# A change to a kernel

A Trainium2 kernel in raw Bass. Each change is traced through the code before it is run; then its result is given, and at the end why.

## The inputs

From the reference program:

~~~python
D_MODEL = 1024
BATCH = 1
SEQ = 512
DEPTH = 2
DEC_BATCH = 8
DEC_SEQ = 1
PAST_LEN = 4096
PAGE_SIZE = 128
N_BRANCH = 4
BR_WIDTH = D_MODEL // N_BRANCH
HEAD_DIM = 64
N_HEADS = BR_WIDTH // HEAD_DIM
RW_H = N_HEADS
RET_H = N_HEADS
GDN_H = N_HEADS
HG_H = N_HEADS
RW_LORA_W = D_MODEL // 16
RW_LORA_A = D_MODEL // 16
RW_LORA_G = D_MODEL // 8
RW_COLS = 3 * BR_WIDTH + RW_LORA_W + RW_LORA_A + RW_LORA_G
RW_GN_EPS = 64e-5
RET_COLS = 4 * BR_WIDTH
ROPE_BASE = 10000.0
GDN_CONV = 4
GDN_CONV_CH = 3 * BR_WIDTH
GDN_COLS = 4 * BR_WIDTH + 2 * GDN_H
HG_COLS = 4 * BR_WIDTH
GATE_COLS = N_BRANCH * D_MODEL
OFF_RET = RW_COLS
OFF_GDN = OFF_RET + RET_COLS
OFF_HG = OFF_GDN + GDN_COLS
OFF_GATE = OFF_HG + HG_COLS
IN_COLS = OFF_GATE + GATE_COLS
D_FF = ((8 * D_MODEL + 3 * 256 - 1) // (3 * 256)) * 256
CHUNK = 64
NORM_EPS = 1e-6
kernel_name = 'hybrid_rwkv7_retnet_gdn_hgrn2_step'
~~~

The reference program's inputs, by name, type and shape:

~~~text
x_prompt: float32 [1, 512, 1024]
x_sample: float32 [8, 1, 1024]
c_prompt: float32 [1, 1024]
c_sample: float32 [8, 1024]
state_rwkv: float32 [2, 8, 4, 64, 64]
state_rwkv_shift: float32 [2, 8, 1, 1024]
state_ret: float32 [2, 8, 4, 64, 64]
state_gdn: float32 [2, 8, 4, 64, 64]
state_gdn_conv: float32 [2, 8, 3, 768]
state_hgrn: float32 [2, 8, 4, 64, 64]
ada_w: float32 [2, 1024, 6144]
ada_b: float32 [2, 6144]
norm_mix_w: float32 [2, 1024]
w_in: float32 [2, 1024, 8200]
rw_mu: float32 [2, 1024]
rw_w0: float32 [2, 256]
rw_w2: float32 [2, 64, 256]
rw_a0: float32 [2, 256]
rw_a2: float32 [2, 64, 256]
rw_g2: float32 [2, 128, 256]
rw_k_k: float32 [2, 256]
rw_k_a: float32 [2, 256]
rw_r_k: float32 [2, 4, 64]
rw_ln_w: float32 [2, 256]
rw_ln_b: float32 [2, 256]
gdn_conv_w: float32 [2, 4, 768]
gdn_a_log: float32 [2, 4]
gdn_dt_bias: float32 [2, 4]
gdn_norm_w: float32 [2, 64]
hg_lb_logits: float32 [2, 256]
hg_norm_w: float32 [2, 256]
w_branch: float32 [2, 4, 256, 1024]
w_out: float32 [2, 1024, 1024]
norm_ffn_w: float32 [2, 1024]
w_gate_up: float32 [2, 1024, 5632]
w_down: float32 [2, 2816, 1024]
final_norm_w: float32 [1024]
~~~

## The kernel

This version passes the check below. Parts that the changes do not touch are left out, as marked.

~~~python
from contextlib import ExitStack
import numpy as np
import concourse.bass as bass
from concourse import mybir
F32 = mybir.dt.float32
F32R = mybir.dt.float32r
U8 = mybir.dt.uint8
ALU = mybir.AluOpType
ACT = mybir.ActivationFunctionType
AX_X = mybir.AxisListType.X
P128 = 128
D = 1024
KT = D // P128
SEQ, DEC = 512, 8
TT = SEQ + DEC
HALF = TT // 2
DEPTH = 2
# ... lines 18 to 24 left out
NMOD = 1 + DEC
RING = 4
LEVELS = 7
NSLOT = 8
HG, RW, GD, RT = range(4)
PLACE = {RW: 0, RT: 1, GD: 2, HG: 3}
NEXP = -float(np.exp(-0.5))
def columns(*named):
    at, out = 0, {}
    for name, n in named:
        out[name] = (at, n)
        at += n
    return out, at
PARAMS, NPARAM = columns(
# ... lines 39 to 41 left out
CONSTS, NCONST = columns(
    ("ident", 128), ("ones", 128), ("blocks", 128), ("rot", 128), ("row0", 128), ("row64", 128), ("incl", 128),
    ("strict", 128), ("i64", 64), ("sel", 256), ("ret_chunk", 8), ("ret_step", 16), ("eps", 1), ("gn_eps", 1),
    ("one", 1), ("zero", 1))
N_ROPE = 2 * TT
N_RET = 4 * CH + 2 * CH + 2 * CH
# ... lines 48 to 53 stand in the diff
PARTS = (("lo", "hi"), ("hi", "lo"), ("hi", "hi"))
PARTS_BESIDE = {HG: 4, RW: 2, GD: 0, RT: 2}
DIAGONAL = 5
BEFORE = {HG: [12, 8, 8, 8, 8], RW: [7, 11, 7, 12, 10, 10, 8, 8] + [5] * DIAGONAL,
          GD: [4, 4, 4, 4, 4, 6, 4, 4, 10, 8, 8, 4] + [5] * DIAGONAL,
          RT: [8, 4, 8]}
PAIR = {HG: [4] * (LEVELS + 1) + [4, 4], RW: [3, 3, 3, 3, 4, 4],
        GD: [4, 4, 3, 3, 4, 4], RT: [3, 3, 3]}
AFTER = {HG: [8, 4, 4, 4], RW: [8, 4, 4, 4, 4], GD: [8, 4, 4, 4], RT: [8, 4, 4, 4]}
IDLE = {n: BEFORE[n] + 2 * PAIR[n] + AFTER[n] for n in range(4)}
STAGES = {n: len(x) for n, x in IDLE.items()}
def plan_layer():
    def gates(n):
        return [("gate", n, m) for m in range(KT)]
    def project(n):
        return [("proj", n, m) for m in range(8)] + ([("beta", n, 0)] if n == GD else [])
    def with_modulation(n, tasks):
        m = N_ADA_FIRST + ADA_STEP * sum(PARTS_BESIDE[x] for x in range(n))
# ... lines 72 to 78 stand in the diff
    beside = {HG: project(RW), RW: gates(HG) + project(GD), GD: gates(RW) + project(RT), RT: gates(GD)}
    beside = {n: with_modulation(n, tasks) for n, tasks in beside.items()}
    plan = project(HG)
    for n in (HG, RW, GD, RT):
        tasks, stages, given, idle = beside[n], STAGES[n], 0, 0
        for i in range(stages):
            plan.append(("mix", n, i))
            idle += IDLE[n][i]
            now = int(len(tasks) * idle / sum(IDLE[n][:-1]) + 1e-9)
            plan += tasks[given:now]
# ... lines 89 to 107 stand in the diff
    def next(self, sem):
        self.n[sem.num] = self.n.get(sem.num, 0) + 1
        return self.n[sem.num]
def build(nc, xt, wall, wbranch, wsmall, params, lora, cond, consts, masks, rope, rettab, logits, fnorm, shift,
          convst, states, y_out, pst_out, sst_out, shift_out, conv_out, xsave):
    plan = plan_layer()
    ctx = ExitStack()
    with ctx:
        def sb(name, shape, dt=F32):
            return ctx.enter_context(nc.sbuf_tensor(name, shape, dt))
        n_ring, n_h, n_pj = RING * 8 * P128, KT * TT, 2 * 8 * TT
# ... lines 119 to 122 left out
        def placed(name, at, shape, dt=F32):
            return nc.alloc_sbuf_tensor_at(name, shape, dt, offset=region_base + 4 * at)
        ring = placed("ring", 0, [P128, RING, 8, P128])
        ring_lo = placed("ring_lo", 0, [P128, RING, 8, P128], F32R)
# ... lines 127 to 135 left out
        assert (2 * FT + 2) * TT <= n_arena + n_pj
        H_hi = sb("H_hi", [P128, KT, TT], F32R)
        w_hi = sb("w_hi", [P128, 2, 8, P128], F32R)
# ... lines 139 to 150 left out
        CS = sb("CS", [P128, (KT - 1) * NMOD + QUARTER])
        CSK = CS[:, 0:KT * NMOD].rearrange("p (k n) -> p k n", k=KT)
        PICK = sb("PICK", [P128, NMOD])
        MOD = sb("MOD", [P128, N_ADA, NMOD])
# ... lines 155 to 159 left out
        SHO = sb("SHO", [P128, 8, NMOD])
        CVI = sb("CVI", [P128, 6, 3, DEC])
        CVO = sb("CVO", [P128, 6, 3, NMOD])
# ... lines 163 to 174 left out
        WK = arena[:, 0:at_tok].rearrange("p (w t i) -> p w t i", w=NSLOT, t=2)
# ... lines 176 to 196 left out
        H_parts, MG_parts, AF_parts = ({"hi": a, "lo": b} for a, b in ((H_hi, H_lo), (MG_hi, MG_lo), (AF_hi, AF_lo)))
# ... lines 198 to 205 left out
        def half_of(lv):
            return slice(256 * (lv % 2), 256 * (lv % 2) + 256)
# ... lines 208 to 223 left out
        def di(i):
            return DI[:, i, :].rearrange("p (t b) -> p t b", t=2)
        def dib(i):
            return DI[:, i, :].unsqueeze(2).to_broadcast([P128, 16, HD])
        INV, INVT = (WK[:, 7].rearrange("p t i -> p (t i)")[:, a:a + 512].rearrange("p (u i) -> p u i", i=BLK)
                     for a in (0, 512))
# ... lines 230 to 235 stand in the diff
        def pj(n, j):
            return PJ[:, n % 2, 2 * j:2 * j + 2, :]
        layer_sems = {}
        for name in ["weights_used", "wb_loaded0", "wb_loaded1", "gemm_done", "evac0", "evac1", "gate_used", "gate_ready",
                     "mix_done_v", "mix_done_a", "operands_v", "operands_a", "for_scalar", "for_vector",
                     "vector_step", "scalar_step", "small_loaded", "state_free", "state_loaded", "store_ready",
                     "stored", "rope_loaded", "branch_ready", "x_ready", "rows_stored", "rows_ready",
                     "hi_made", "pool_step", "parts_ready", "beta_split", "x_saved"] + [f"x_loaded{i}" for i in range(KT // 2)
                     ] + [f"ring{i}" for i in range(RING)]:
            layer_sems[name] = ctx.enter_context(nc.semaphore(name))
        s = layer_sems
        weights_used, wb_loaded = s["weights_used"], [s["wb_loaded0"], s["wb_loaded1"]]
        gemm_done, evac = s["gemm_done"], [s["evac0"], s["evac1"]]
# ... lines 249 to 257 left out
        hi_made, pool_step, parts_ready, beta_split = s["hi_made"], s["pool_step"], s["parts_ready"], s["beta_split"]
        x_saved, x_loaded = s["x_saved"], [s[f"x_loaded{i}"] for i in range(KT // 2)]
        ring_full = [s[f"ring{i}"] for i in range(RING)]
        nums = sorted(x.num for x in s.values())
        assert nums == list(range(nums[0], nums[0] + len(nums)))
# ... lines 263 to 268 left out
        CG = WK[:, 1, 0, 0:KT * NMOD].rearrange("p (k n) -> p k n", k=KT)
        CI = WK[:, 2, 0, 0:KT * NMOD].rearrange("p (k n) -> p k n", k=KT)
        top, total = WK[:, 0, 0, 8:10], WK[:, 0, 0, 24:26]
        MKF = SCF[:, 0:(LEVELS + 1) * P128].rearrange("p (l i) -> p l i", l=LEVELS + 1)
        with nc.Block() as blk:
            @blk.sync
            def _(sp):
                for dst, src in ((X[:, :, :], xt), (CN[:, :], consts), (MKF, masks), (CI, cond),
                                 (LG, logits), (FN[:, :], fnorm)):
                    sp.dma_start(dst, src).then_inc(init_loaded, 16)
                sp.wait_ge(init_loaded, 96)
            @blk.vector
            def _(dve):
                count = Count()
                def step(ins):
                    ins.then_inc(init_step, 1)
                    dve.wait_ge(init_step, count.next(init_step))
# ... lines 286 to 290 left out
                for l in range(DEPTH):
                    step(dve.tensor_tensor(LE[:, l, :], LG[:, l, :], top, ALU.subtract))
                dve.wait_ge(init_act, 2)
                step(dve.tensor_copy(total, LE[:, 0, :]))
                for l in range(1, DEPTH):
                    step(dve.tensor_tensor(total, total, LE[:, l, :], ALU.add))
                step(dve.reciprocal(total, total))
                step(dve.memset(LB[:, 0, :], 0.0))
                step(dve.tensor_reduce(WK[:, 3, 0, 0:8].rearrange("p (h q) -> p q h", h=2),
                                       cst("ident").rearrange("p (q h x) -> p q h x", h=2, x=SBLK), AX_X, ALU.add))
                step(dve.tensor_reduce(HALVES[:, :], WK[:, 3, 0, 0:8].rearrange("p (h q) -> p h q", h=2), AX_X, ALU.add))
                for l in range(1, DEPTH):
                    step(dve.tensor_tensor(LE[:, l, :], LE[:, l, :], total, ALU.mult))
                    step(dve.tensor_tensor(LB[:, l, :], LB[:, l - 1, :], LE[:, l, :], ALU.add))
                step(dve.memset(CS[:, :], 0.0))
                step(dve.tensor_tensor(CSK, CI, CG, ALU.mult))
                step(dve.tensor_reduce(PICK[:, :], cst("ident").rearrange("p (c n) -> p n c", c=4)[:, 0:NMOD, :], AX_X, ALU.add))
            @blk.scalar
            def _(act):
# ... lines 310 to 314 left out
        with nc.Fori(0, DEPTH) as layer:
            blk_cm = nc.Block()
            blk = blk_cm.__enter__()
            def of_layer(x):
                return x[bass.ds(layer, 1)]
            last_use, wb_last, large_count, shared = [], [], 0, 0
            def within(n):
                return [(weights_used, shared + j + 1) for j in range(n)]
# ... lines 323 to 337 stand in the diff
                    large_count += 1
                    if m % 2:
                        wb_last.append(large_count)
            for _ in range(KT + 2 * FT):
                large_count += 1
                last_use.append((gemm_done, large_count))
            for i in range(FT):
                end = 8 * i + 8
                if end % FT:
                    shared += 1
                    last_use.append((weights_used, shared))
                else:
                    last_use.append((gemm_done, large_count + end // FT))
            splits = [(i, kind) for i, (kind, _) in enumerate(wall_tiles()) if kind != "ada"]
            consumer, at = [-1] * N_ADA_FIRST, []
            for x, (kind, n, m) in enumerate(plan):
# ... lines 354 to 363 stand in the diff
                products += 2 if kind == "gate" else kind != "mix"
                if kind == "gate" and n in (RW, GD):
# ... lines 366 to 372 stand in the diff
            def _(sp):
                for dst, src in ((PR[:, :], of_layer(params).rearrange("l p n -> (l p) n")),
                                 (LO[:, :, :], of_layer(lora).rearrange("l p k n -> (l p) k n")),
                                 (wsm[:, :, :], of_layer(wsmall).rearrange("l p k n -> (l p) k n")),
                                 (SHI[:, :, :], of_layer(shift).rearrange("l p k n -> (l p) k n")),
                                 (CVI[:, :, :, :], of_layer(convst).rearrange("l p k j n -> (l p) k j n"))):
# ... lines 379 to 388 stand in the diff
                    i += 1
                for kind, n, m in plan:
# ... lines 391 to 397 stand in the diff
                        load_tile(i)
                        i += 1
                    if kind == "gate" and m % 2:
                        if b >= 2:
                            sp.wait_ge(gemm_done, wb_last[b - 2])
                        sp.dma_start(WB[:, b % 2], wb_l[b]).then_inc(wb_loaded[b % 2], 16)
                        b += 1
                while i < N_WALL:
# ... lines 406 to 408 left out
            def _(pool):
                zero = cst("zero").unsqueeze(2).to_broadcast([P128, 8, P128])
                pool.wait_ge(small_loaded, 80)
                pool.tensor_tensor(wsm_hi[:, :, :], wsm[:, :, :], zero[:, :, 0:64], ALU.add).then_inc(beta_split, 1)
                pool.wait_ge(beta_split, 1)
                pool.tensor_tensor(wsm_lo[:, :, :], wsm[:, :, :], wsm_hi[:, :, :].bitcast(F32), ALU.subtract
                                   ).then_inc(beta_split, 1)
# ... lines 416 to 422 stand in the diff
                    wait_for_tile(pool, j)
                    hi = w_hi[:, j % 2]
                    if j in on_scalar:
# ... lines 426 to 435 stand in the diff
                used = [0, 0]
                def operands(most=FILL, sem=operands_v):
                    fill(most)
                    pe.wait_ge(sem, count.next(sem))
# ... lines 440 to 447 stand in the diff
                    if g >= 2:
                        pe.wait_ge(evac[g % 2], g // 2)
                    return gm[:, g % 2]
                def split_tile():
# ... lines 452 to 458 stand in the diff
                            ins = pe.matmul(out[:, hf, 0:HALF], w[a][:, k, :], src[b][:, k, HALF * hf:HALF * (hf + 1)],
                                            start=first and a == "lo", stop=last and a == b)
                            if last and (a, b, hf) == ("hi", "hi", 1):
# ... lines 462 to 472 stand in the diff
                    yield from large(H_parts, {"hi": wsm_hi, "lo": wsm_lo}, 64)
                def gate(n, m):
                    yield from large(H_parts)
                    if m == 0:
                        pe.wait_ge(branch_ready, count.next(branch_ready))
                    if m % 2 == 0:
                        pe.wait_ge(wb_loaded[m // 2 % 2], 16 * (2 * n + m // 4 + 1))
                    out = bank()
                    for hf in range(2):
                        for k in range(2):
                            ins = pe.matmul(out[:, hf, 0:HALF], WB[:, m // 2 % 2, m % 2, k, :],
                                            Y[:, k, HALF * hf:HALF * (hf + 1)], start=k == 0, stop=k == 1)
# ... lines 485 to 508 stand in the diff
                current = [None]
                begun, finished, due = [0], [0], [0]
                may_begin, mixed = [False], set()
                products_of = [2 if x[0] == "gate" else 1 for x in tasks]
                def begin():
                    kind, n, m = tasks[begun[0]]
# ... lines 515 to 521 stand in the diff
                            and sum(products_of[:i + 1]) <= sum(products_of[:due[0]]) + 2)
                def fill(most=FILL):
                    for _ in range(most):
                        if current[0] is None and may_start():
                            begin()
                        if current[0] is None:
                            break
                        if next(current[0], "end") == "end":
                            current[0] = None
                            finished[0] += 1
                def finish():
# ... lines 533 to 535 left out
                    if current[0] is None:
                        begin()
                    for _ in current[0]:
# ... lines 539 to 541 left out
                def h_tile(k):
                    pe.wait_ge(operands_v, count.next(operands_v))
# ... lines 544 to 562 left out
                def scores(j, cp, kk, qq):
                    for t in range(2):
                        for ci in range(2):
                            for e in range(2):
                                c = slice(CH * (2 * cp + ci), CH * (2 * cp + ci + 1))
                                r = slice(HD * e, HD * (e + 1))
# ... lines 569 to 572 left out
                def diagonal_scores(kk, qq):
                    for t in range(2):
                        for c in range(NC):
                            for b in range(CH // BLK):
                                for e in range(2):
                                    s = slice(CH * c + BLK * b, CH * c + BLK * (b + 1))
                                    r = slice(HD * e, HD * (e + 1))
# ... lines 580 to 583 left out
                def inverse(cp):
                    def blocks():
                        for u in range(8):
                            for a in (0, 2 * BLK):
                                yield u, u // 2 * NC + 2 * cp + u % 2, slice(a, a + BLK), slice(a + BLK, a + 2 * BLK)
# ... lines 589 to 601 left out
                    top, low = slice(0, 2 * BLK), slice(2 * BLK, 4 * BLK)
# ... lines 603 to 612 left out
                def chunk(n, c, qin, ain):
                    cs = slice(CH * c, CH * (c + 1))
# ... lines 615 to 632 left out
                    if c % 2:
                        pe.wait_ge(operands_a, count.next(operands_a))
# ... lines 635 to 676 left out
                def hgrn():
# ... lines 678 to 682 left out
                    to_tokens(0, pj(HG, 2))
                    to_tokens(1, WK[:, 3]).then_inc(mix_done_v, 1)
                    yield
                    for cp in range(2):
                        for lv in range(LEVELS + 1):
                            operands()
                            if lv == 0:
                                scores(lv % 2, cp, pj(HG, 1), pj(HG, 0)).then_inc(mix_done_v, 1)
# ... lines 691 to 693 left out
                        for ci in range(2):
                            chunk(HG, 2 * cp + ci, WK[:, 2], None)
                            yield
                    yield from samples(HG)
                    yield from rms_out()
                def rwkv():
# ... lines 700 to 721 left out
                    for _ in range(DIAGONAL):
# ... lines 723 to 744 left out
                def gdn():
                    for _ in range(6):
                        yield
                    for _ in range(2):
# ... lines 749 to 770 left out
                    for t in range(2):
                        for e in range(2):
                            for b in range(CH // BLK):
                                s = slice(BLK * b, BLK * (b + 1))
# ... lines 775 to 778 left out
                    for _ in range(DIAGONAL):
# ... lines 780 to 811 left out
                        for ci in range(2):
                            chunk(RT, 2 * cp + ci, WK[:, 2], None)
                            yield
                    yield from samples(RT)
                    yield from rms_out()
                pe.wait_ge(small_loaded, 80)
# ... lines 818 to 824 stand in the diff
                mixers = {HG: hgrn(), RW: rwkv(), GD: gdn(), RT: retention()}
                for kind, n, m in plan[1:]:
                    if kind == "mix":
                        next(mixers[n])
                        if m == STAGES[n] - 1:
                            mixed.add(n)
                    else:
                        finish()
                for m in range(KT):
                    for _ in large(MG_parts, due=None if m else (lambda k: pe.wait_ge(x_ready, k + 1))):
                        pass
                pe.wait_ge(operands_v, count.next(operands_v))
                feature_sums()
                for m in range(2 * FT):
                    for _ in large(H_parts, due=None if m else h_tile):
                        pass
                pe.wait_ge(x_ready, KT + 1)
                i, w = 0, None
                for m in range(KT):
                    out = bank()
# ... lines 845 to 850 stand in the diff
                                                AF_parts[b][:, f, HALF * hf:HALF * (hf + 1)],
                                                start=f == 0 and a == "lo", stop=f == FT - 1 and a == b)
                        if f == FT - 1:
                            ins.then_inc(gemm_done, 1)
                        elif i % 8 == 7:
                            ins.then_inc(weights_used, 1)
                        i += 1
            @blk.scalar
            def _(act):
                count = Count()
                g = [0]
                def step(ins, sem=scalar_step):
                    ins.then_inc(sem, 1)
                    act.wait_ge(sem, count.next(sem))
                def from_vector():
                    act.wait_ge(for_scalar, count.next(for_scalar))
                def products():
                    act.wait_ge(mix_done_a, count.next(mix_done_a))
                def rsqrt(out, src, scale, eps, sem=for_vector):
                    step(act.activation(out, src, ACT.Ln, scale=scale, bias=cst(eps)))
                    step(act.activation(out, out, ACT.Exp, scale=-0.5), sem)
                def large_done(columns=HALF):
                    g[0] += 1
                    act.wait_ge(gemm_done, g[0])
# ... lines 875 to 883 stand in the diff
                def norm(sh):
                    from_vector()
                    step(act.activation(H_hi[:, :, SEQ:TT], H[:, :, SEQ:TT], ACT.Copy), for_vector)
                    for k in range(KT):
                        from_vector()
                        step(act.activation(H_hi[:, k, 0:SEQ], H[:, k, 0:SEQ], ACT.Identity,
                                            bias=MOD[:, sh + k, 0:1]), for_vector)
                def round_weights():
                    while rounded[0] < len(splits) and rounded[0] not in on_scalar:
                        rounded[0] += 1
                    j = rounded[0]
                    rounded[0] += 1
                    if j < len(splits):
                        wait_for_tile(act, j)
                        act.activation(w_hi[:, j % 2], ring[:, splits[j][0] % RING], ACT.Copy).then_inc(hi_made, 1)
                def load_states(n):
                    act.wait_ge(state_free, n + 1)
                    act.dma_start(SD, of_layer(states)[:, n].rearrange("l p b v -> (l p) b v")
                                  ).then_inc(state_loaded, 16)
                def samples(n):
                    step(act.activation(mark[:, :], cst("one")[0:4], ACT.Copy), for_vector)
                    yield
                    act.wait_ge(store_ready, n + 1)
                    act.dma_start(of_layer(sst_out)[:, n].rearrange("l p b v -> (l p) b v"), SD).then_inc(stored, 16)
                    for e in range(2):
                        r = slice(HD * e, HD * e + HD)
# ... lines 910 to 915 left out
                def take_chunk(c, out):
                    products()
                    step(act.activation(out[:, :, CH * c:CH * (c + 1)],
                                        mx[:, 2, 0:256].rearrange("p (t i) -> p t i", t=2), ACT.Copy), operands_a)
                def inverse():
                    products()
                    for a, sem in ((BLK, scalar_step), (3 * BLK, operands_a)):
                        r = slice(a, a + BLK)
                        step(act.activation(PRODUCT[r, :, 0:BLK], mx[r, 0, 0:8 * BLK].rearrange("p (u i) -> p u i", u=8),
                                            ACT.Copy), sem)
                    yield
                    products()
                    r = slice(2 * BLK, 4 * BLK)
                    step(act.activation(PRODUCT[r, :, :], mx[r, 3, :].rearrange("p (u i) -> p u i", u=8), ACT.Copy),
                         operands_a)
                    yield
                def rms_out(n):
# ... lines 933 to 935 left out
                    dst = pj(n, 3) if n == HG else WK[:, 2]
# ... lines 937 to 939 left out
                def hgrn():
                    load_states(HG)
                    x = pj(HG, 1)
                    act.wait_ge(evac[0], (g[0] + 1) // 2)
                    act.wait_ge(evac[1], g[0] // 2)
                    step(act.activation(WK[:, 0], pj(HG, 0), ACT.Sigmoid))
# ... lines 946 to 972 left out
                    yield from samples(HG)
                    yield from rms_out(HG)
                def rwkv():
# ... lines 976 to 978 left out
                    step(act.activation(MT, units(cst("zero").to_broadcast([P128, P128])), ACT.Copy))
# ... lines 980 to 991 left out
                    step(act.activation(q4(WK[:, 2]), quad, ACT.Copy), for_vector)
# ... lines 993 to 1002 left out
                    p = slice(0, SEQ)
# ... lines 1004 to 1008 left out
                    for _ in range(DIAGONAL):
# ... lines 1010 to 1025 left out
                def gdn():
# ... lines 1027 to 1031 left out
                    for f in range(6):
                        step(act.activation(WK[:, f // 2, f % 2, :], PJ[:, 0, f, :], ACT.Copy, scale=par("conv_w", 18 + f)),
                             for_vector)
                    for _ in range(5):
# ... lines 1036 to 1040 left out
                    for _ in range(2):
# ... lines 1042 to 1052 left out
                    p = slice(0, SEQ)
# ... lines 1054 to 1061 left out
                    for _ in range(DIAGONAL):
# ... lines 1063 to 1076 left out
                def retention():
                    load_states(RT)
                    for _ in range(3):
# ... lines 1080 to 1083 left out
                            take_chunk(2 * cp + ci, WK[:, 6])
                            yield
                    yield from samples(RT)
                    yield from rms_out(RT)
                act.wait_ge(small_loaded, 80)
                step(act.activation(NA[:, :], par("a_log")[0:4], ACT.Exp), for_vector)
# ... lines 1090 to 1096 stand in the diff
                mixers = {HG: hgrn(), RW: rwkv(), GD: gdn(), RT: retention()}
                for x, (kind, n, m) in enumerate(plan):
# ... lines 1099 to 1105 stand in the diff
                        src, done = large_done()
                        act.activation(h2(PJ[:, n % 2, m, :]), src, ACT.Copy).then_inc(done, 1)
                    elif kind == "beta":
                        src, done = large_done()
                        act.activation(h2(AB[:, :]), src[0:64], ACT.Copy).then_inc(done, 1)
                    else:
                        src, done = large_done()
# ... lines 1113 to 1115 left out
                        act.activation(h2(GT[:, :]), src, ACT.Sigmoid).then_inc(done, 1)
                        g[0] += 1
                        if n == RT and m:
                            step(act.activation(MG_hi[:, m - 1, :], MG[:, m - 1, :], ACT.Copy), for_vector)
# ... lines 1120 to 1122 left out
                step(act.activation(MG_hi[:, KT - 1, :], MG[:, KT - 1, :], ACT.Copy), for_vector)
# ... lines 1124 to 1136 left out
                def round_inner(f):
                    taken_by_vector(before_ffn + 2 * f + 2)
                    step(act.activation(AF_hi[:, f, :], AT[:, f % 2, :], ACT.Copy), for_vector)
                for f in range(FT):
                    src, _ = large_done()
# ... lines 1142 to 1150 left out
                for _ in range(len(splits) - rounded[0]):
# ... lines 1152 to 1155 left out
            def _(dve):
                count = Count()
                g = [0]
                tt, ts, stt = dve.tensor_tensor, dve.tensor_scalar, dve.scalar_tensor_tensor
                MUL, ADD, SUB = ALU.mult, ALU.add, ALU.subtract
                p = slice(0, SEQ)
                def step(ins, sem=vector_step):
                    ins.then_inc(sem, 1)
                    dve.wait_ge(sem, count.next(sem))
                def issue(ins, sem=vector_step):
                    ins.then_inc(sem, 1)
                    count.next(sem)
                def from_scalar():
                    dve.wait_ge(for_vector, count.next(for_vector))
                def products():
                    dve.wait_ge(mix_done_v, count.next(mix_done_v))
                def large_done():
                    g[0] += 1
                    dve.wait_ge(gemm_done, g[0])
# ... lines 1175 to 1178 left out
                def projected(n):
# ... lines 1180 to 1183 left out
                    step(dve.memset(S[:, :, :], 0.0), state_free if n in (HG, RT) else vector_step)
                def norm(w, sc, sh):
                    a = MOD[:, sc:sc + KT, :]
                    step(stt(a, a, 1.0, par(w, 0, KT).unsqueeze(2).to_broadcast([P128, KT, NMOD]), ADD, MUL))
# ... lines 1188 to 1201 left out
                def cumulate(out, src):
                    for t in range(2):
                        for c in range(NC):
                            cs = slice(CH * c, CH * (c + 1))
# ... lines 1206 to 1257 left out
                def inverse(n, cp):
# ... lines 1259 to 1262 left out
                    for b in range(CH // BLK):
                        r = slice(BLK * b, BLK * (b + 1))
# ... lines 1265 to 1268 left out
                    for a in (0, 2 * BLK):
                        r = slice(a, a + BLK)
                        issue(ts(MT[r, :, a + BLK:a + 2 * BLK], mx[r, 1, 0:8 * BLK].rearrange("p (u i) -> p u i", u=8),
                                 -1.0, None, MUL))
                    r = slice(BLK, 2 * BLK)
# ... lines 1274 to 1277 left out
                    top, low = slice(0, 2 * BLK), slice(2 * BLK, 4 * BLK)
# ... lines 1279 to 1331 left out
                def free_y():
                    dve.wait_ge(gemm_done, g[0])
                def rms_out(n, out, weight):
# ... lines 1335 to 1338 left out
                    if n != HG:
                        step(tt(pj(n, 3), pj(n, 3), WK[:, 2], MUL))
                    free_y()
                    if weight is None:
# ... lines 1343 to 1361 left out
                def hgrn():
                    q, k, v = pj(HG, 0), pj(HG, 1), pj(HG, 2)
                    projected(HG)
# ... lines 1365 to 1394 left out
                    for cp in range(2):
                        cs = slice(256 * cp, 256 * (cp + 1))
# ... lines 1397 to 1411 left out
                        for ci in range(2):
                            chunk(HG, 2 * cp + ci)
                            yield
                    yield from samples(HG, WK[:, 3])
                    yield from rms_out(HG, WK[:, 3], "hg_norm")
# ... lines 1417 to 1632 left out
                def modulation(m0, n=ADA_STEP):
                    src, done = large_done()
                    taken(tt(MOD[:, m0:m0 + n, :], src[:, 0, 0:n * NMOD].rearrange("p (m n) -> p m n", n=NMOD),
                             par("ada_b", m0, n).unsqueeze(2).to_broadcast([P128, n, NMOD]), ADD), done)
# ... lines 1637 to 1639 left out
                def residual(m, at):
                    src, done = large_done()
                    x = X[:, m, :]
                    step(ts(h2(WR), src, MOD[:, at + m, 0:1], None, MUL))
                    step(tt(WR[:, SEQ:TT], src[:, 1, HALF - DEC:HALF], MOD[:, at + m, 1:], MUL))
                    taken(tt(x, x, WR, ADD), done)
# ... lines 1646 to 1659 left out
                for kind, m in first_modulation():
                    if kind == "turn":
# ... lines 1662 to 1665 left out
                mixers = {HG: hgrn(), RW: rwkv(), GD: gdn(), RT: retention()}
                for kind, n, m in plan:
                    if kind == "mix":
                        next(mixers[n])
                    elif kind == "turn":
                        modulation(m)
                    elif kind in ("proj", "beta", "ada"):
                        g[0] += 1
                    else:
                        g[0] += 1
                        dve.wait_ge(evac[(g[0] - 1) % 2], (g[0] + 1) // 2)
                        src, done = large_done()
                        if n == HG:
                            dve.wait_ge(x_saved, 16)
                            taken(tt(h2(MG[:, m, :]), src, h2(GT[:, :]), MUL), done)
                            step(dve.tensor_copy(NA[:, :], NA[:, :]), gate_used)
                        else:
                            taken(tt(h2(GT[:, :]), src, h2(GT[:, :]), MUL), done)
# ... lines 1684 to 1703 left out
                for f in range(FT):
                    src, done = large_done()
                    dve.wait_ge(gate_ready, f + 1)
                    taken(tt(h2(AT[:, f % 2, :]), src, h2(GT[:, :]), MUL), done)
                    if f:
                        split_inner(f - 1, vector_step)
                    src, done = large_done()
                    taken(tt(h2(AT[:, f % 2, :]), src, h2(AT[:, f % 2, :]), MUL), done)
# ... lines 1712 to 1716 left out
        with nc.Block() as blk:
            @blk.vector
            def _(dve):
# ... lines 1720 to 1722 left out
                for i, half in enumerate((4, 2, 1)):
                    dve.tensor_tensor(H[:, 0:half, :], H[:, 0:half, :], H[:, half:2 * half, :], ALU.add
# ... lines 1725 to 1732 left out
            def _(pe):
# ... lines 1734 to 1739 left out
            def _(act):
# ... lines 1741 to 1747 left out
            def _(sp):
                sp.wait_ge(final_y, KT)
                sp.dma_start(y_out, H[:, :, :]).then_inc(y_stored, 16)
                sp.wait_ge(y_stored, 16)
# ... lines 1752 to 1806 left out
def kernel(**inputs):
# ... lines 1808 to 1813 left out
    off = {RW: 0, RT: rw_cols, GD: rw_cols + 4 * R, HG: rw_cols + 8 * R + 8}
    off_gate = off[HG] + 4 * R
# ... lines 1816 to 1822 left out
    ada = a["ada_w"].reshape(DEPTH, KT // 2, 2, P128, N_ADA // ADA_STEP, N_COND).transpose(0, 4, 1, 3, 2, 5)
    ada = ada.reshape(DEPTH, N_ADA, P128, 8, P128)
# ... lines 1825 to 1829 left out
    wall = np.empty((DEPTH, N_WALL, P128, 8, P128), f)
    for i, (kind, m) in enumerate(wall_tiles()):
        wall[:, i] = {"ada": lambda: ada[:, m], "proj": lambda: by_mixer[m // 8][:, m % 8],
                      "gate": lambda: gates[m // 8][:, m % 8], "out": lambda: w_out[:, m],
                      "gu": lambda: gu[:, m // 2 + FT * (m % 2)], "down": lambda: down[:, m]}[kind]()
    wbranch = np.empty((DEPTH, 16, P128, 2, 2, P128), f)
    for n in (HG, RW, GD, RT):
# ... lines 1837 to 1842 left out
    def put(name, x):
        at, n = PARAMS[name]
        params[:, :, at:at + n] = x.reshape(DEPTH, n, P128).transpose(0, 2, 1)
    for name, key in (("norm_mix", "norm_mix_w"), ("norm_ffn", "norm_ffn_w"), ("ada_b", "ada_b"), ("mu", "rw_mu"),
                      ("w0", "rw_w0"), ("a0", "rw_a0"), ("k_k", "rw_k_k"), ("k_a", "rw_k_a"), ("r_k", "rw_r_k"),
                      ("ln_w", "rw_ln_w"), ("ln_b", "rw_ln_b"), ("conv_w", "gdn_conv_w"), ("hg_norm", "hg_norm_w")):
        put(name, a[key])
    put("gdn_norm", np.tile(a["gdn_norm_w"], (1, 4)))
    for name, key in (("a_log", "gdn_a_log"), ("dt_bias", "gdn_dt_bias")):
        params[:, 0:4, PARAMS[name][0]] = a[key]
# ... lines 1853 to 1859 left out
    st = {RW: "state_rwkv", RT: "state_ret", GD: "state_gdn", HG: "state_hgrn"}
# ... lines 1861 to 1871 left out
        args.append(nc.dram_tensor(name, x.shape, mybir.dt.from_np(x.dtype), kind="ExternalInput").ap())
    outs = [("y", (P128, KT, TT)), ("pst", (DEPTH, 4, P128, 2, HD)), ("sst", (DEPTH, 4, P128, 16, HD)),
            ("shift_new", (DEPTH, P128, 8, NMOD)), ("conv_new", (DEPTH, P128, 6, 3, NMOD))]
    for name, shape in outs:
        args.append(nc.dram_tensor(name, shape, F32, kind="ExternalOutput").ap())
# ... lines 1877 to 1884 left out
    sh = r["shift_new"].transpose(0, 3, 2, 1).reshape(DEPTH, NMOD, 1, D)
    cv = r["conv_new"].transpose(0, 4, 3, 2, 1).reshape(DEPTH, NMOD, 3, 6 * P128)
    return (y[None, 0:SEQ], y[SEQ:, None], pst[RW], sh[:, 0:1], pst[RT], pst[GD], cv[:, 0:1], pst[HG],
            sst[RW], sh[:, 1:], sst[RT], sst[GD], cv[:, 1:], sst[HG])
~~~

## The check

Each version is built for the chip and then run in the instruction-level simulator with its race detector on. The run must end, and the outputs must be finite and agree with the reference within bounds. A version can fail by a data race, a semaphore race, a deadlock, NaN or inf, wrong values, a read of memory that it has not written, or a refusal by the build. The simulator fills memory that was never written with NaN and refuses most reads of bytes that still belong to an earlier tile.

## Change 1, to the kernel above

~~~diff
--- before.py
+++ after.py
@@ -48,6 +48,7 @@
 N_ADA = 6 * KT
 N_ADA_FIRST = 2 * KT
 ADA_STEP = 4
+ADA_TILES = ADA_STEP // 2
 N_COND = ADA_STEP * P128
 QUARTER = P128 // 4
 FILL, FILL_SHORT, FILL_CHUNK = 30, 0, 8
@@ -72,7 +73,7 @@
         first = len(tasks) - 2 * PARTS_BESIDE[n]
         out = tasks[:first]
         for i in range(first, len(tasks), 2):
-            out += [("ada", n, m), tasks[i], ("turn", n, m), tasks[i + 1]]
+            out += [("ada", n, m), tasks[i], ("ada", n, m + ADA_TILES), tasks[i + 1], ("turn", n, m)]
             m += ADA_STEP
         return out
     assert N_ADA_FIRST + sum(PARTS_BESIDE.values()) * ADA_STEP == N_ADA
@@ -89,19 +90,40 @@
             given = now
     return plan + gates(RT)
 def first_modulation():
-    pairs = [(m, m + ADA_STEP) for m in range(0, N_ADA_FIRST, 2 * ADA_STEP)]
-    return [(kind, m) for pair in pairs for kind in ("ada", "turn") for m in pair]
+    out = []
+    for m in range(0, N_ADA_FIRST, 2 * ADA_STEP):
+        out += [("ada", m + j) for j in range(0, 2 * ADA_STEP, ADA_TILES)]
+        out += [("turn", m), ("turn", m + ADA_STEP)]
+    return out
 def wall_tiles():
     tiles = [("ada", m) for m in range(N_ADA_FIRST)]
     for kind, n, m in plan_layer():
         if kind == "ada":
-            tiles += [("ada", m + j) for j in range(ADA_STEP)]
+            tiles += [("ada", m + j) for j in range(ADA_TILES)]
         if kind in ("proj", "gate"):
             tiles.append((kind, n * 8 + m))
     tiles += [("out", m) for m in range(KT)]
     tiles += [("gu", 2 * f + j) for f in range(FT) for j in range(2)]
     return tiles + [("down", i) for i in range(FT)]
 N_WALL = len(wall_tiles())
+def loads():
+    tiles = wall_tiles()
+    order = list(range(N_WALL))
+    for i in range(ADA_TILES, N_WALL):
+        if tiles[i][0] != "ada" and tiles[i - 1][0] == "ada":
+            at = order.index(i)
+            order[at - ADA_TILES:at + 1] = [i] + order[at - ADA_TILES:at]
+    slot, turn, previous = {}, {}, {}
+    held, times = [None] * RING, [0] * RING
+    for i in order:
+        r = min(range(RING), key=lambda r: -1 if held[r] is None else held[r])
+        assert held[r] is None or held[r] < i and all(x is not None for x in held)
+        slot[i], previous[i] = r, held[r]
+        held[r] = i
+        times[r] += 1
+        turn[i] = times[r]
+    return order, slot, turn, previous
+LOADS, SLOT, TURN, PREVIOUS = loads()
 class Count:
     def __init__(self):
         self.n = {}
@@ -230,6 +252,7 @@
         COLUMNS = {n: WK[:, w].rearrange("p t i -> p (t i)") for n, w in ((RW, 5), (GD, 4))}
         DECAY = WK[:, 2].rearrange("p t i -> p (t i)")[:, 0:512].rearrange("p (u i) -> p u i", i=BLK)
         ROWS, COLS = SCF[:, 0:1024], SCF[:, 1024:2048]
+        AD_FIRST = [room[:, j, 0:N_COND] for room in (WK[:, 6], WK[:, 7]) for j in range(2)]
         AD = {n: [room[:, j, 0:N_COND] for j in range(2)] for n, room in
               ((HG, WK[:, 7]), (RW, PJ[:, 1, 0:2]), (GD, PJ[:, 0, 4:6]), (RT, WK[:, 4]))}
         i64b = cst("i64").unsqueeze(1).to_broadcast([P128, 16, HD])
@@ -323,15 +346,15 @@
             for kind, _ in first_modulation():
                 large_count += 1
                 if kind == "ada":
-                    last_use += within(ADA_STEP - 1) + [(gemm_done, large_count)]
-                    shared += ADA_STEP - 1
+                    last_use += within(ADA_TILES - 1) + [(gemm_done, large_count)]
+                    shared += ADA_TILES - 1
             for kind, n, m in plan:
                 if kind == "mix":
                     continue
                 large_count += 1
                 if kind == "ada":
-                    last_use += within(ADA_STEP - 1)
-                    shared += ADA_STEP - 1
+                    last_use += within(ADA_TILES - 1)
+                    shared += ADA_TILES - 1
                 if kind not in ("beta", "turn"):
                     last_use.append((gemm_done, large_count))
                 if kind == "gate":
@@ -354,10 +377,15 @@
                 if kind in ("proj", "gate"):
                     at.append(x)
                 if kind in ("proj", "gate", "ada"):
-                    consumer += [x] * (ADA_STEP if kind == "ada" else 1)
+                    consumer += [x] * (ADA_TILES if kind == "ada" else 1)
             mixing = len(at)
+            room_after, latest = {}, -1
+            for i in LOADS:
+                if PREVIOUS[i] is not None and PREVIOUS[i] < len(consumer):
+                    latest = max(latest, consumer[PREVIOUS[i]])
+                room_after[i] = latest
             on_scalar = {j for j, (i, _) in enumerate(splits)
-                         if j >= mixing + 2 or (j >= 2 and consumer[i - RING] <= at[j - 2])}
+                         if j >= mixing + 2 or (j >= 2 and room_after[i] <= at[j - 2])}
             rounds_after = {at[j - 2]: j in on_scalar for j in range(2, mixing + 2)}
             products, pool_sums = len(first_modulation()), {}
             for x, (kind, n, m) in enumerate(plan):
@@ -366,7 +394,7 @@
                     pool_sums[at.index(x)] = (m, products)
             def wait_for_tile(engine, j):
                 i = splits[j][0]
-                engine.wait_ge(ring_full[i % RING], 16 * (i // RING + 1))
+                engine.wait_ge(ring_full[SLOT[i]], 16 * TURN[i])
                 if j >= 2:
                     engine.wait_ge(*last_use[splits[j - 2][0]])
             @blk.sync
@@ -379,10 +407,14 @@
                     sp.dma_start(dst, src).then_inc(small_loaded, 16)
                 wall_l = of_layer(wall).rearrange("l n p k m -> (l n) p k m")
                 wb_l = of_layer(wbranch).rearrange("l n p j k m -> (l n) p j k m")
+                loaded = [0]
                 def load_tile(i):
-                    if i >= RING:
-                        sp.wait_ge(*last_use[i - RING])
-                    sp.dma_start(ring[:, i % RING], wall_l[i]).then_inc(ring_full[i % RING], 16)
+                    while i in LOADS[loaded[0]:]:
+                        x = LOADS[loaded[0]]
+                        loaded[0] += 1
+                        if PREVIOUS[x] is not None:
+                            sp.wait_ge(*last_use[PREVIOUS[x]])
+                        sp.dma_start(ring[:, SLOT[x]], wall_l[x]).then_inc(ring_full[SLOT[x]], 16)
                 i, b = 0, 0
                 for _ in range(N_ADA_FIRST):
                     load_tile(i)
@@ -391,7 +423,7 @@
                     if kind == "proj" and (n, m) == (HG, 4):
                         sp.dma_start(xsave, X[:, :, :]).then_inc(x_saved, 16)
                     if kind == "ada":
-                        for _ in range(ADA_STEP):
+                        for _ in range(ADA_TILES):
                             load_tile(i)
                             i += 1
                     if kind in ("proj", "gate"):
@@ -416,7 +448,7 @@
                 scalar_made = 0
                 for j, (i, _) in enumerate(splits):
                     for jx in range(max(0, j - 2), j):
-                        if jx in pool_sums and (jx == j - 2 or i - RING < len(consumer) and consumer[i - RING] > at[jx]):
+                        if jx in pool_sums and (jx == j - 2 or room_after[i] > at[jx]):
                             m, product = pool_sums.pop(jx)
                             pool.wait_ge(evac[(product - 1) % 2], (product + 1) // 2)
                             pool.tensor_tensor(MG[:, m, :], MG[:, m, :], GT[:, :], ALU.add).then_inc(gate_used, 1)
@@ -426,10 +458,11 @@
                         scalar_made += 1
                         pool.wait_ge(hi_made, scalar_made)
                     else:
-                        pool.tensor_tensor(hi, ring[:, i % RING], zero, ALU.add).then_inc(pool_step, 1)
+                        pool.tensor_tensor(hi, ring[:, SLOT[i]], zero, ALU.add).then_inc(pool_step, 1)
                         pool.wait_ge(pool_step, j + 1 - scalar_made)
-                    pool.tensor_tensor(ring_lo[:, i % RING], ring[:, i % RING], hi.bitcast(F32), ALU.subtract
-                                       ).then_inc(parts_ready, 1)
+                    for k in (slice(0, 4), slice(4, 8)):
+                        pool.tensor_tensor(ring_lo[:, SLOT[i], k], ring[:, SLOT[i], k], hi[:, k].bitcast(F32), ALU.subtract
+                                           ).then_inc(parts_ready, 1)
             @blk.tensor
             def _(pe):
                 count = Count()
@@ -440,8 +473,8 @@
                 def ring_tile():
                     i = used[0]
                     used[0] += 1
-                    pe.wait_ge(ring_full[i % RING], 16 * (i // RING + 1))
-                    return ring[:, i % RING]
+                    pe.wait_ge(ring_full[SLOT[i]], 16 * TURN[i])
+                    return ring[:, SLOT[i]]
                 def bank():
                     g = used[1]
                     used[1] += 1
@@ -452,7 +485,9 @@
                     i = used[0]
                     used[0] += 1
                     pe.wait_ge(parts_ready, count.next(parts_ready))
-                    return {"hi": w_hi[:, (count.n[parts_ready.num] - 1) % 2], "lo": ring_lo[:, i % RING]}
+                    return {"hi": w_hi[:, (count.n[parts_ready.num] - 1) // 2 % 2], "lo": ring_lo[:, SLOT[i]]}
+                def second_half():
+                    pe.wait_ge(parts_ready, count.next(parts_ready))
                 def split_product(out, w, src, k, first, last):
                     for a, b in PARTS:
                         for hf in range(2):
@@ -462,11 +497,14 @@
                                 ins.then_inc(gemm_done, 1)
                             yield ins
                 def large(src, w=None, rows=P128, due=None):
+                    halved = w is None
                     w = w or split_tile()
                     out = bank()
                     for k in range(KT):
                         if due:
                             due(k)
+                        if halved and k == 4:
+                            second_half()
                         yield from split_product(out[0:rows], w, src, k, k == 0, k == KT - 1)
                 def beta():
                     pe.wait_ge(beta_split, 2)
@@ -485,24 +523,26 @@
                             if (hf, k) == (1, 1):
                                 ins.then_inc(gemm_done, 1)
                             yield
-                def ada():
+                def ada(m):
+                    k0 = KT // 2 * (m // ADA_TILES % 2)
                     out = bank()
-                    for k in range(0, KT, 2):
+                    for k in range(0, KT // 2, 2):
                         w = ring_tile().rearrange("p (j a) m -> p j (a m)", j=2)
                         for j in range(2):
                             c = (k + j) % 4 * QUARTER
-                            ins = pe.matmul(out[c:c + QUARTER, 0, :], CS[:, NMOD * (k + j):NMOD * (k + j) + QUARTER], w[:, j, :], start=k + j < 4,
-                                            stop=k + j >= KT - 4)
+                            ins = pe.matmul(out[c:c + QUARTER, 0, :], CS[:, NMOD * (k0 + k + j):NMOD * (k0 + k + j) + QUARTER], w[:, j, :], start=True,
+                                            stop=True)
                             if j:
-                                ins.then_inc(gemm_done if k + j == KT - 1 else weights_used, 1)
-                            yield
-                            yield
-                def turn(n, m):
+                                ins.then_inc(gemm_done if k + j == KT // 2 - 1 else weights_used, 1)
+                            yield
+                            yield
+                def turn(rooms, m):
                     out = bank()
                     for j in range(ADA_STEP):
-                        ins = pe.matmul(out[:, 0, NMOD * j:NMOD * (j + 1)],
-                                        AD[n][m // ADA_STEP % 2][:, P128 * j:P128 * (j + 1)],
-                                        PICK[:, :], start=True, stop=True)
+                        for h in range(2):
+                            ins = pe.matmul(out[:, 0, NMOD * j:NMOD * (j + 1)],
+                                            rooms[(m // ADA_TILES + h) % len(rooms)][:, P128 * j:P128 * (j + 1)],
+                                            PICK[:, :], start=h == 0, stop=h == 1)
                         yield
                     ins.then_inc(gemm_done, 1)
                 tasks = [x for x in plan if x[0] != "mix"]
@@ -515,7 +555,7 @@
                     begun[0] += 1
                     first = begun[0] == 1
                     current[0] = {"proj": lambda: large(H_parts, due=h_tile if first else None), "beta": beta,
-                                  "gate": lambda: gate(n, m), "ada": ada, "turn": lambda: turn(n, m)}[kind]()
+                                  "gate": lambda: gate(n, m), "ada": lambda: ada(m), "turn": lambda: turn(AD[n], m)}[kind]()
                 def may_start():
                     i = begun[0]
                     return (i < len(tasks) and may_begin[0] and (tasks[i][0] != "gate" or tasks[i][1] in mixed)
@@ -818,7 +858,7 @@
                 pe.wait_ge(operands_v, count.next(operands_v))
                 feature_sums()
                 for kind, m in first_modulation():
-                    for _ in ada() if kind == "ada" else turn(HG, m):
+                    for _ in ada(m) if kind == "ada" else turn(AD_FIRST, m):
                         pass
                 finish()
                 may_begin[0] = True
@@ -845,6 +885,8 @@
                     for f in range(FT):
                         if i % 8 == 0:
                             w = split_tile()
+                        if i % 8 == 4:
+                            second_half()
                         for a, b in PARTS:
                             for hf in range(2):
                                 ins = pe.matmul(out[:, hf, 0:HALF], w[a][:, i % 8, :],
@@ -875,9 +917,9 @@
                     return gm[:, (g[0] - 1) % 2, :, 0:columns], evac[(g[0] - 1) % 2]
                 def skip():
                     g[0] += 1
-                def take_modulation(n, m):
+                def take_modulation(rooms, m):
                     src, done = large_done(N_COND)
-                    act.activation(AD[n][m // ADA_STEP % 2], src[:, 0, :], ACT.Copy).then_inc(done, 1)
+                    act.activation(rooms[m // ADA_TILES % len(rooms)], src[:, 0, :], ACT.Copy).then_inc(done, 1)
                 def root_mean_square():
                     products()
                     rsqrt(h2(GT[:, :]), mx[:, 0:2, 0:HALF], 1.0 / D, "eps")
@@ -1090,7 +1132,7 @@
                 step(act.activation(H[:, 4:, :], X[:, 4:, :], ACT.Square), for_vector)
                 root_mean_square()
                 for kind, m in first_modulation():
-                    take_modulation(HG, m) if kind == "ada" else skip()
+                    take_modulation(AD_FIRST, m) if kind == "ada" else skip()
                 norm(0)
                 rounded = [0]
                 gates = 0
@@ -1099,7 +1141,7 @@
                     if kind == "mix":
                         next(mixers[n])
                     elif kind == "ada":
-                        take_modulation(n, m)
+                        take_modulation(AD[n], m)
                     elif kind == "turn":
                         skip()
                     elif kind == "proj":
~~~

### Trace

1. The hunks in order.
 - Constants: `ADA_TILES = 2`.
 - `with_modulation`: each pair of tasks now carries two "ada" (m, m+2), then one "turn".
 - `first_modulation`: four ada, then two turns; `wall_tiles` emits 2 tiles per ada.
 - `loads()`: new load order, with SLOT, TURN and PREVIOUS over RING = 4.
 - `AD_FIRST`: four rooms in WK 6 and WK 7.
 - `last_use`, `consumer`, `room_after`, `on_scalar`: accounting.
 - `wait_for_tile`, `load_tile`, Pool slots: new slot and turn; Pool's low part is split in two, with `parts_ready` +2 per tile.
 - PE: `split_tile`, `second_half`, `large`, `ada(m)`, `turn(rooms, m)`, down loop.
 - Scalar: `take_modulation(rooms, m)`.

2. Tile counts. N_ADA = 48 and N_ADA_FIRST = 16. First: m over 0 and 8, so ada 0,2,4,6, turns 0,4, then ada 8,10,12,14, turns 8,12. That is 8 ada × 2 tiles = 16, as `tiles = [("ada", m) for m in range(16)]`. In the plan, 8 parts × 2 ada × 2 tiles = 32. The sum is 48, so N_WALL is unchanged.

3. Data layout. The host's ada reshape gives (DEPTH, group, kpair, p, 2, N_COND), flattened to index m = 4·group + kpair. Ada m=0 reads tiles 0,1, k 0..3; m=2 reads tiles 2,3, k 4..7. `k0 = 4 * (m // 2 % 2)` gives 0 and 4. For N_ADA_FIRST + 4i the parity holds, since m starts at a multiple of 4. Closed.

4. PE ada: k in 0,2; j in 0,1; c = (k+j)%4·32 gives 0, 32, 64, 96. Each is `start=True, stop=True` in its own quadrant of one bank. The Trainium skill's PSUM page states that `first_mm` clears bank × written quadrants only, so the four do not disturb one another, and nothing accumulates. The stationary slice is `CS[:, 9*kk : 9*kk+32]`; its greatest end is 63+32 = 95, and CS has 7·9+32 = 95 columns. Rows 9..31 of a quadrant hold other k's products, as before, and PICK selects columns 0..8 of each quadrant. The output fills all 128 partitions.

5. Increments: j=1 at k=0 gives weights_used, at k=2 (k+j = 3 = KT//2−1) gemm_done. Accounting: `within(1) + [(gemm_done, large_count)]`, shared += 1. In the plan, `within(1)`, shared += 1, then the append for kinds other than beta/turn. Two entries per ada. These match. Generator yields: two per j, so 8 per ada.

6. Turn: for each j, h=0 `start=True`, h=1 `start=False`, into columns 9j..9j+8 of one bank. Group j+1's start clears bits of the whole bank after group j has closed both matmuls. No group is open across another. The rooms: m//2 % len. AD[n] with two rooms: m multiple of 4, m//2 even, so h gives rooms 0 and 1. Scalar writes `rooms[m // 2 % 2]`: m → 0, m+2 → 1. AD_FIRST: turn 0 uses rooms 0,1; turn 4 uses 2,3; turn 8: 8//2 = 4 → 0,1; turn 12 → 2,3. Scalar: ada 0,2,4,6 → 0,1,2,3. Matched.

7. What orders turn's read of AD after the scalar copy? `bank()` waits evac[g%2] ≥ g//2, covering product g−2. In the plan, order per part is ada(m) at g, task at g+1, ada(m+2) at g+2, task at g+3, turn at g+4. With non-gate tasks, turn's bank wait covers g+2, so ada(m+2) is evacuated, and ada(m) at g+2's wait. With gate tasks each takes two products: the second gate product is even later. Closed for the plan.
 In first_modulation: ada at g0..g0+3, turns at g0+4 and g0+5. Turn 0 (g=4) waits for evacuation of g=2, and reads products 0,1. Product 1 was waited at g=3. Turn 4 (g=5) waits for g=3, and reads products 2,3; product 2 was waited at g=4. For the second group, offset 6: g=6,7,8,9, turns 10, 11: even offset, same relation.

8. WAR on rooms. Scalar's copy of ada 8 (g=6) writes room 0, read by turn 0 (g=4). Scalar waits `gemm_done` ≥ 7, after turn 0's increment 5, and PE matmuls complete in order. In the plan, next part's ada(m+4) is at least the product after the turn, with the same wait. Closed.

9. Is AD's memory free in the plan at the new times? AD[HG] = WK[:,7], AD[RW] = PJ[:,1,0:2], AD[GD] = PJ[:,0,4:6], AD[RT] = WK[:,4]. The rooms are the same buffers; the first write of a part still comes before the same task, but the last turn now comes after the last task instead of before it. For each n the parts sit at the end of beside[n], and `now` uses `sum(IDLE[n][:-1])`, so all tasks are given by the stage before last. For HG, project(RW) tasks write PJ[:,1,...], not WK 7. For RW, beside is gates(HG)+project(GD), writing PJ[:,0]; room is PJ[:,1,0:2]. GD's: PARTS_BESIDE is 0. For RT: gates(GD).
 Could scalar's "ada" write land in PJ[:,1,0:2] while RW's mixer still uses it? The first ada comes at `first = len - 4`, as before with 2 parts. The second write position moved later, not earlier: formerly ada, task, turn, task per part, one ada writing room m//4%2; now room 1 is written in part one by ada(m+2), one task earlier than part two's ada. RW's count of list entries also changes from 4 to 5 per part, so placement in stages shifts: len(tasks) for RW = 8+9+... = 17 + 6 = 23 against 21 before. Positions of first ada: index 13, reached at fraction 14/23 against 14/21, that is earlier in stages.

10. Quantify. RW: BEFORE 8 entries [7,11,7,12,10,10,8,8] = 73, +25 = 98 (13 stages); 2·PAIR = 2·20 = 40 → 138 (25 stages); AFTER 8,4,4,4,4, less the last = 20 → 158. Fraction 14/23 = 0.609 → idle 96.2, reached at 98, stage 12 (index). Before: 14/21 = 0.667 → 105.3, reached at 107 or 108, stage 15. So scalar now writes PJ[:,1,0] after its mixer stage 12 rather than 15. Whether RW's pj 0 (its first j) is still read by the vector engine then? A hazard needs a reader of pj(RW,0) prompt columns between idle 98 and 107.

11. Narrowing it. The room is 512 of 520 columns, so decode columns survive. The passing version wrote all of `PJ[:, 1, 0, 0:512]` at 107, before pair cp=1 starts (118), so cp=1's columns of t=0 were already dead. A cp=0-only read at stages 13..15 could be exposed. Room 1 moves from about 138 (18/21) to 110 (16/23), again in the pairs. RT: first ada from 5/12·54 = 22.5 (stage 3) to 5/14·54 = 19.3 (idle 20, stage 2), just before its pairs. HG: room 0 stays at stage 0; room 1 moves from stage 4 to stage 2. The mixer bodies are left out, and no printed line reads these rooms there: `chunk` gets `WK[:, 2]` in HG and RT.

12. Load order. Tiles 0..13 go round the slots. Then 16 comes ahead of 14 and 15: held {12,13,10,11}, so 16 → slot 2 (previous 10), 14 → slot 3 (11), 15 → slot 0 (12), 17 → slot 1 (13), 18 → slot 3 (14). In the interleave T2 A0 A1 T5 A3 A4: T5 takes the slot of the tile before A0, A3 takes A0's, A4 takes A1's. Every previous tile is consumed without needing the waiting one, and `held[r] < i` holds. No cycle.

13. Does SP reach WB in time? For gates g4, g5 in RT, WB is issued after g5's call. Before it come A3 (previous A0) and A4 (previous A1), both used before g4. Gate g4's wait for `wb_loaded` is met.

14. Ring semaphores: the next turn on a slot is issued only after `last_use[PREVIOUS]`, so `16 * TURN` is met by one load's full count. No two loads in flight share a semaphore.

15. `parts_ready`: tile t gives 2t+1 and 2t+2. `split_tile` counts to 2t+1, index (2t)//2%2 = t%2, matching `w_hi[:, j % 2]`. `second_half` at k=4, and in the down loop at i%8 == 4, takes 2t+2. Beta passes w, so `halved` is False. The last matmul follows both halves, so gemm_done still frees the slot. Pool's second half touches k 4..7 while PE reads k 0..3: disjoint bytes. Both Pool operations read hi after the `hi_made` or `pool_step` wait.

16. Scalar rounding: `room_after[i]` is the running maximum of consumers of displaced tiles, which covers the in-order SP queue. The scalar rounds tile j only if that is ≤ at[j−2]. Pool's sum goes before the tile wait when `room_after[i] > at[jx]`. No wait circle.

17. AD_FIRST's WK 6 is new at layer start. Printed start-of-layer code uses X, H, GT, MOD and not WK 6; the block boundary separates the previous layer. HG's vector work follows `modulation`, which waits gemm_done of the turns.

18. Weighing. Slots, counts, room parity and PSUM groups all close on printed lines. The riskiest new access is the scalar's earlier write of `PJ[:, 1, 0:2]` beside RW. It rests on the hidden mixer being done with those prompt columns; the older placement inside pair 0 argues so. If it fails, it would be a race or wrong values. The access with a printed closing is turn's read of two rooms, closed by `pe.wait_ge(evac[g % 2], g // 2)`. The forecast is a pass.

Verdict before the run: it passes the check (chance of passing: 77 in 100).

### Result

The version read memory that it had not written, or went out of bounds.

~~~text
RuntimeError: Attempt to read data for sbuf tensor ring_49 (id: 7) accessed memory that's potentially conflicting with
  - ring_lo_50 (line 146, 
~~~

## Trying a fix

The message, cut after "line 146,", reports a read of `ring_49` over bytes that belong to `ring_lo_50`. Change 1 moved every printed user of a ring tile to `SLOT`, except `round_weights`, which waits through `wait_for_tile` for `SLOT[i]` but still reads `ring[:, splits[j][0] % RING]`. `loads()` puts tile 16 in slot 2 and tile 18 in slot 3. Tile 18 is j = 2 and is on the scalar engine, since its `room_after` is -1. There, 18 % 4 names slot 2, where Pool has written tile 16 through `ring_lo`; tile 20 replaces it only later. The new slot order set this off. A repair must make the scalar read the slot it waited for. Restoring `% RING` elsewhere would undo the order. No other printed ring access keeps the old index.

~~~diff
--- before.py
+++ after.py
@@ -938,5 +938,5 @@
                     if j < len(splits):
                         wait_for_tile(act, j)
-                        act.activation(w_hi[:, j % 2], ring[:, splits[j][0] % RING], ACT.Copy).then_inc(hi_made, 1)
+                        act.activation(w_hi[:, j % 2], ring[:, SLOT[splits[j][0]]], ACT.Copy).then_inc(hi_made, 1)
                 def load_states(n):
                     act.wait_ge(state_free, n + 1)
~~~

The scalar engine now reads the slot whose `ring_full` it awaited, and Pool overwrites that slot through `ring_lo` only after `hi_made`. The next load there waits for the tile's last use. No count or space total changes. What may still show is a fault hidden behind the first: the earlier scalar write of `PJ[:, 1, 0:2]` beside the RW mixer, whose body is left out, or a ring index in a left-out line. A pass is the likelier outcome. Chance of passing: 80 in 100.

The patched version passed the check.

The patched version passes. This confirms that the stale index was the fault and that none hidden behind it fails the check; it was not run on a chip. The patch cures the fault: the scalar engine reads the slot whose load it awaited. It adds no wait and gives up nothing of the change. The risk at `PJ[:, 1, 0:2]` named in the forecast did not show, though the mixer body is left out.

## Why change 1 failed

The deciding rule comes from the code: a wait on `ring_full[SLOT[i]]` vouches for tile `i` in that slot, and Pool may write its low part over a slot only once the high part has been made from the same slot. Before the change, loader, waits and readers all used `i % RING`, so the awaited slot and the slot read were one, and Pool's wait on `hi_made` held back its overwrite.

On a chip (not run) the high part would come from another tile's bytes. The load of tile 20 into slot 2 waits only for tile 16's last use, as this read does, so the two are also unordered.

The trace in hindsight. Step 16 left out the deciding check, and its "only if" is too strong, since `on_scalar` also takes every `j >= mixing + 2`. It tests when the scalar engine rounds, not where it reads. Step 12 already had "18 → slot 3 (14)"; setting that beside the index in `round_weights` would have shown the mismatch. Step 15 repeats the gap: "Both Pool operations read hi after the `hi_made` or `pool_step` wait" orders the read of hi but assumes that hi was made from the right slot.

Step 1 listed only `take_modulation` under Scalar. The ring index in `round_weights`, an untouched reader of the ring printed between two scalar hunks, was checked by no step. Step 18's claim "Slots, counts, room parity and PSUM groups all close on printed lines" was therefore false. The doubt about `PJ[:, 1, 0:2]` was not borne out: the patched version keeps that placement and passes. Step 9's "The second write position moved later, not earlier" is false, though harmless: the first write of room 1 moved earlier, as the end of that same sentence and step 11 (138 to 110) say.

To carry over. When a change replaces an index rule such as `i % RING` by a table, search the whole kernel, unchanged lines included, for every use of the old rule, and for each use compare slot numbers at a tile that it touches and for which the two rules differ.
